# Pool engine in the SSD convolution: small extra engine instructions around the accumulating shift DMAs of each group

A Trainium2 kernel in raw Bass, reviewed for correctness before it was run.

## The reference

~~~python
import math
import jax, jax.numpy as jnp
from jax import lax
import numpy as np
D_MODEL = 2048
BATCH = 1
SEQ = 256
DEPTH = 1
SSM_EXPAND = 2
SSM_D_INNER = SSM_EXPAND * D_MODEL
SSM_HEAD_DIM = 64
SSM_HEADS = SSM_D_INNER // SSM_HEAD_DIM
SSM_GROUPS = 8
SSM_HEADS_PER_GROUP = SSM_HEADS // SSM_GROUPS
SSM_STATE = 128
SSM_CONV = 4
SSM_CHUNK = 256
SSM_CONV_CH = SSM_D_INNER + 2 * SSM_GROUPS * SSM_STATE
ATT_HEAD_DIM = 64
ATT_HEADS = D_MODEL // (2 * ATT_HEAD_DIM)
ATT_QK = 2 * ATT_HEADS * ATT_HEAD_DIM
ATT_V = ATT_HEADS * 2 * ATT_HEAD_DIM
Q_BLOCK = 128
ROPE_THETA = 10000.0
FFN_HIDDEN = (((8 * D_MODEL + 2) // 3 + 255) // 256) * 256
IN_SIZES = (SSM_D_INNER, SSM_CONV_CH, SSM_HEADS, ATT_QK, ATT_QK, ATT_V, D_MODEL, D_MODEL)
IN_TOTAL = sum(IN_SIZES)
NORM_EPS = 1e-6
SUBLN_EPS = 1e-5
kernel_name = "hybrid_gated_ssd_diffattn_swiglu"
def _in_splits():
    out, acc = [], 0
    for n in IN_SIZES[:-1]:
        acc += n
        out.append(acc)
    return out
def rms_norm(x, w, eps):
    xf = x.astype(jnp.float32)
    y = xf * lax.rsqrt(jnp.mean(xf * xf, axis=-1, keepdims=True) + eps)
    return (y * w.astype(jnp.float32)).astype(x.dtype)
def rotary(x, positions):
    half = x.shape[-1] // 2
    inv_freq = ROPE_THETA ** (-jnp.arange(half, dtype=jnp.float32) / half)
    ang = positions.astype(jnp.float32)[:, None] * inv_freq[None, :]
    cos = jnp.cos(ang)[None, :, None, :]
    sin = jnp.sin(ang)[None, :, None, :]
    xf = x.astype(jnp.float32)
    x1, x2 = xf[..., :half], xf[..., half:]
    return jnp.concatenate([x1 * cos - x2 * sin, x2 * cos + x1 * sin], axis=-1).astype(x.dtype)
def causal_depthwise_conv(u, w, b):
    k = w.shape[0]
    out = lax.conv_general_dilated(
        u, w[:, None, :].astype(u.dtype), window_strides=(1,), padding=[(k - 1, 0)],
        dimension_numbers=('NWC', 'WIO', 'NWC'), feature_group_count=u.shape[-1])
    return out + b.astype(u.dtype)
def ssd_chunked(xs, dt, A, Bm, Cm):
    b, s, g, r, p = xs.shape
    n = Bm.shape[-1]
    l = SSM_CHUNK
    pad = (-s) % l
    xdt = xs.astype(jnp.float32) * dt[..., None]
    dA = dt * A
    Bf = Bm.astype(jnp.float32)
    Cf = Cm.astype(jnp.float32)
    if pad:
        xdt = jnp.pad(xdt, ((0, 0), (0, pad), (0, 0), (0, 0), (0, 0)))
        dA = jnp.pad(dA, ((0, 0), (0, pad), (0, 0), (0, 0)))
        Bf = jnp.pad(Bf, ((0, 0), (0, pad), (0, 0), (0, 0)))
        Cf = jnp.pad(Cf, ((0, 0), (0, pad), (0, 0), (0, 0)))
    c = (s + pad) // l
    xdt = xdt.reshape(b, c, l, g, r, p)
    Bc = Bf.reshape(b, c, l, g, n)
    Cc = Cf.reshape(b, c, l, g, n)
    a_cs = jnp.cumsum(jnp.transpose(dA.reshape(b, c, l, g, r), (0, 3, 4, 1, 2)), axis=-1)
    causal = jnp.tril(jnp.ones((l, l), dtype=bool))
    decay_in = jnp.exp(jnp.where(causal, a_cs[..., :, None] - a_cs[..., None, :], -jnp.inf))
    cb = jnp.einsum('bclgn,bcsgn->bgcls', Cc, Bc)
    y_diag = jnp.einsum('bgrcls,bcsgrp->bclgrp', cb[:, :, None] * decay_in, xdt)
    decay_to_end = jnp.transpose(jnp.exp(a_cs[..., -1:] - a_cs), (0, 3, 4, 1, 2))
    states = jnp.einsum('bclgn,bclgrp->bcgrpn', Bc, xdt * decay_to_end[..., None])
    a_tot = jnp.pad(a_cs[..., -1], ((0, 0), (0, 0), (0, 0), (1, 0)))
    t_cs = jnp.cumsum(a_tot, axis=-1)
    chunk_causal = jnp.tril(jnp.ones((c + 1, c + 1), dtype=bool))
    decay_chunk = jnp.exp(jnp.where(chunk_causal, t_cs[..., :, None] - t_cs[..., None, :], -jnp.inf))
    states = jnp.concatenate([jnp.zeros_like(states[:, :1]), states], axis=1)
    states_in = jnp.einsum('bgrzc,bcgrpn->bzgrpn', decay_chunk, states)[:, :-1]
    decay_from_start = jnp.transpose(jnp.exp(a_cs), (0, 3, 4, 1, 2))
    y_off = jnp.einsum('bclgn,bcgrpn->bclgrp', Cc, states_in) * decay_from_start[..., None]
    y = (y_diag + y_off).reshape(b, c * l, g, r, p)
    return y[:, :s]
def mamba2_branch(z, xbc, dt_raw, conv_w, conv_b, dt_bias, a_log, d_skip, norm_w):
    b, s, _ = z.shape
    G, R, P, N = SSM_GROUPS, SSM_HEADS_PER_GROUP, SSM_HEAD_DIM, SSM_STATE
    xbc = jax.nn.silu(causal_depthwise_conv(xbc, conv_w, conv_b))
    xs, Bm, Cm = jnp.split(xbc, [SSM_D_INNER, SSM_D_INNER + G * N], axis=-1)
    xs = xs.reshape(b, s, G, R, P)
    Bm = Bm.reshape(b, s, G, N)
    Cm = Cm.reshape(b, s, G, N)
    dt = jax.nn.softplus(dt_raw.astype(jnp.float32) + dt_bias.astype(jnp.float32)).reshape(b, s, G, R)
    A = -jnp.exp(a_log.astype(jnp.float32)).reshape(G, R)
    y = ssd_chunked(xs, dt, A, Bm, Cm)
    y = y + d_skip.astype(jnp.float32).reshape(G, R)[..., None] * xs.astype(jnp.float32)
    y = y.reshape(b, s, SSM_D_INNER) * jax.nn.silu(z.astype(jnp.float32))
    y = y.reshape(b, s, G, SSM_D_INNER // G)
    y = y * lax.rsqrt(jnp.mean(y * y, axis=-1, keepdims=True) + SUBLN_EPS)
    y = y.reshape(b, s, SSM_D_INNER) * norm_w.astype(jnp.float32)
    return y.astype(z.dtype)
def diff_attention(q, k, v, q_norm_w, k_norm_w, lq1, lk1, lq2, lk2, subln_w, lam_init):
    b, s, _ = q.shape
    H, Dh = ATT_HEADS, ATT_HEAD_DIM
    q = q.reshape(b, s, 2 * H, Dh)
    k = k.reshape(b, s, 2 * H, Dh)
    v = v.reshape(b, s, H, 2 * Dh).astype(jnp.float32)
    pos = jnp.arange(s, dtype=jnp.int32)
    q = rotary(rms_norm(q, q_norm_w, NORM_EPS), pos).astype(jnp.float32)
    k = rotary(rms_norm(k, k_norm_w, NORM_EPS), pos).astype(jnp.float32)
    f = lambda t: t.astype(jnp.float32)
    lam = jnp.exp(jnp.sum(f(lq1) * f(lk1))) - jnp.exp(jnp.sum(f(lq2) * f(lk2))) + lam_init
    scale = Dh ** -0.5
    outs = []
    for i in range(s // Q_BLOCK):
        q0 = i * Q_BLOCK
        kv = q0 + Q_BLOCK
        sc = jnp.einsum('bqhd,bkhd->bhqk', q[:, q0:kv], k[:, :kv]) * scale
        mask = jnp.arange(kv)[None, :] <= (q0 + jnp.arange(Q_BLOCK))[:, None]
        sc = jnp.where(mask, sc, -jnp.inf)
        pr = jax.nn.softmax(sc, axis=-1).reshape(b, H, 2, Q_BLOCK, kv)
        wts = pr[:, :, 0] - lam * pr[:, :, 1]
        outs.append(jnp.einsum('bhqk,bkhe->bqhe', wts, v[:, :kv]))
    o = jnp.concatenate(outs, axis=1)
    o = rms_norm(o, subln_w, SUBLN_EPS) * (1.0 - lam_init)
    return o.reshape(b, s, ATT_V).astype(q.dtype)
def setup_inputs(seed: int = 0) -> dict:
    key = jax.random.key(seed)
    ks = jax.random.split(key, 24)
    f32 = jnp.float32
    L = DEPTH
    def normal(k, shape, scale):
        return jax.random.normal(k, shape, f32) * scale
    dt0 = jnp.exp(jax.random.uniform(ks[5], (L, SSM_HEADS), f32, math.log(1e-3), math.log(1e-1)))
    return {
        'x': normal(ks[0], (BATCH, SEQ, D_MODEL), 1.0),
        'mix_norm_w': 1.0 + normal(ks[1], (L, D_MODEL), 0.02),
        'w_in': normal(ks[2], (L, D_MODEL, IN_TOTAL), D_MODEL ** -0.5),
        'conv_w': normal(ks[3], (L, SSM_CONV, SSM_CONV_CH), SSM_CONV ** -0.5),
        'conv_b': normal(ks[4], (L, SSM_CONV_CH), 0.02),
        'dt_bias': dt0 + jnp.log(-jnp.expm1(-dt0)),
        'a_log': jnp.log(jax.random.uniform(ks[6], (L, SSM_HEADS), f32, 1.0, 16.0)),
        'd_skip': 1.0 + normal(ks[7], (L, SSM_HEADS), 0.02),
        'ssm_norm_w': 1.0 + normal(ks[8], (L, SSM_D_INNER), 0.02),
        'w_ssm_proj': normal(ks[9], (L, SSM_D_INNER, D_MODEL), SSM_D_INNER ** -0.5),
        'q_norm_w': 1.0 + normal(ks[10], (L, ATT_HEAD_DIM), 0.02),
        'k_norm_w': 1.0 + normal(ks[11], (L, ATT_HEAD_DIM), 0.02),
        'lambda_q1': normal(ks[12], (L, ATT_HEAD_DIM), 0.1),
        'lambda_k1': normal(ks[13], (L, ATT_HEAD_DIM), 0.1),
        'lambda_q2': normal(ks[14], (L, ATT_HEAD_DIM), 0.1),
        'lambda_k2': normal(ks[15], (L, ATT_HEAD_DIM), 0.1),
        'subln_w': 1.0 + normal(ks[16], (L, 2 * ATT_HEAD_DIM), 0.02),
        'w_attn_proj': normal(ks[17], (L, ATT_V, D_MODEL), ATT_V ** -0.5),
        'w_out': normal(ks[18], (L, D_MODEL, D_MODEL), D_MODEL ** -0.5),
        'ffn_norm_w': 1.0 + normal(ks[19], (L, D_MODEL), 0.02),
        'w_ffn_gate': normal(ks[20], (L, D_MODEL, FFN_HIDDEN), D_MODEL ** -0.5),
        'w_ffn_up': normal(ks[21], (L, D_MODEL, FFN_HIDDEN), D_MODEL ** -0.5),
        'w_ffn_down': normal(ks[22], (L, FFN_HIDDEN, D_MODEL), FFN_HIDDEN ** -0.5),
    }
def reference(x, mix_norm_w, w_in, conv_w, conv_b, dt_bias, a_log, d_skip, ssm_norm_w, w_ssm_proj,
              q_norm_w, k_norm_w, lambda_q1, lambda_k1, lambda_q2, lambda_k2, subln_w, w_attn_proj,
              w_out, ffn_norm_w, w_ffn_gate, w_ffn_up, w_ffn_down):
    splits = _in_splits()
    for layer in range(DEPTH):
        lam_init = 0.8 - 0.6 * math.exp(-0.3 * layer)
        h = rms_norm(x, mix_norm_w[layer], NORM_EPS)
        proj = jnp.einsum('bsd,dn->bsn', h, w_in[layer])
        z, xbc, dt_raw, q, k, v, g_ssm, g_att = jnp.split(proj, splits, axis=-1)
        y_ssm = mamba2_branch(z, xbc, dt_raw, conv_w[layer], conv_b[layer], dt_bias[layer],
                              a_log[layer], d_skip[layer], ssm_norm_w[layer])
        y_att = diff_attention(q, k, v, q_norm_w[layer], k_norm_w[layer], lambda_q1[layer],
                               lambda_k1[layer], lambda_q2[layer], lambda_k2[layer],
                               subln_w[layer], lam_init)
        b_ssm = jnp.einsum('bse,ed->bsd', y_ssm, w_ssm_proj[layer])
        b_att = jnp.einsum('bse,ed->bsd', y_att, w_attn_proj[layer])
        merged = jax.nn.sigmoid(g_ssm) * b_ssm + jax.nn.sigmoid(g_att) * b_att
        x = x + jnp.einsum('bsd,de->bse', merged, w_out[layer]).astype(x.dtype)
        h = rms_norm(x, ffn_norm_w[layer], NORM_EPS)
        a = jax.nn.silu(jnp.einsum('bsd,df->bsf', h, w_ffn_gate[layer])) * jnp.einsum('bsd,df->bsf', h, w_ffn_up[layer])
        x = x + jnp.einsum('bsf,fd->bsd', a, w_ffn_down[layer]).astype(x.dtype)
    return x
_drawn_inputs = setup_inputs
def setup_inputs(seed=0):
    import zlib
    import numpy as np
    out = dict(_drawn_inputs(seed))
    spreads = {}
    factors = {'conv_b': 4.219,
     'd_skip': 8.0,
     'ssm_norm_w': 5.824,
     'q_norm_w': 6.723,
     'k_norm_w': 7.165,
     'lambda_q2': 8.0,
     'subln_w': 7.018,
     'ffn_norm_w': 4.587}
    for name, (base, spread) in spreads.items():
        noise = np.random.default_rng([zlib.crc32(name.encode()), seed]).standard_normal(out[name].shape)
        drawn = base * np.exp(spread * noise) if base else spread * noise
        out[name] = __import__('jax').numpy.asarray(drawn.astype(out[name].dtype))
    for name, factor in factors.items():
        out[name] = (out[name] * factor).astype(out[name].dtype)
    return out
~~~

## The kernel before

This version passed the check below.

Parts that the change does not touch are left out, as marked.

~~~python
from contextlib import ExitStack, contextmanager
import concourse.bass as bass
import numpy as np
from concourse import mybir
F32 = mybir.dt.float32
F32R = mybir.dt.float32r
BF16 = mybir.dt.bfloat16
ALU = mybir.AluOpType
ACT = mybir.ActivationFunctionType
AX = mybir.AxisListType.X
P = 128
T = 256
TT = T // P
D = 2048
KD = D // P
DI = 2 * D
KI = DI // P
HS = 64
HP = 64
G = 8
HG = HS // G
NS = 128
TAPS = 4
XBC = DI + 2 * G * NS
NA = 16
DH = 64
STARTED = 2
FF = 5632
KF = FF // P
CW = 512
CT = CW // P
UK = 2
RING = 4
LEAD = 4
UPC = KD // UK
WARM_START, WARM_TILE, WARM_UNIT = 8, 12, 0
H_STEPS = ((4, 5), (6,), (7,), (), (), (), (), ())
H_UNITS = ((2, 3), (4, 5), (6,), (7,), (), (), (), ())
X_PIECES = ((0, 1), (1, 2), (2, 4), (4, 6), (6, 8))
FFN_SEVENS = (0, 1)
FFN_PLAIN = 2
FFN_HEAD = ("G0", "G1", "U0", "U1", "G2", "G3", "U2", "U3",
            "g0", "P1A", "g1", "P5A", "g2", "P6A", "g3", "P1B", "P7A", "u0", "P6B", "u1", "P7B", "u2", "P5B", "u3")
FFN_PAIR = ("P2A", "P2B", "g0", "P4A", "g1", "P1A", "P4B", "g2", "P5A", "P1B", "P6A", "g3", "P7A",
            "P3A", "u0", "P6B", "P3B", "u1", "P7B", "u2", "P5B", "u3")
FFN_TAIL = tuple(name for name in FFN_PAIR if name[:2] not in ("P1", "P5", "P6", "P7"))
FFN_DOWN = ("D0", "D1", "D2", "D3")
PRODUCTS = ("P1", "P2", "P3", "P5", "P7", "P6", "P4")
def ring_loads(names):
    return [name for name in names if name[0] != "P" or name[:2] in ("P2", "P3")]
S1, S2, S3, S4 = 0, 1, 2, 3
PROJ_SETS = KI // (2 * UK)
PROJ_SEVENS = (2, 5)
OUT_SETS = KD // (2 * UK)
OUT_ORDER = (0, 2, 1, 3)
OUT_SEVEN = 1
OUT_FIRST = 2 * PROJ_SETS
SEVEN_AT = [g * PROJ_SETS + s for g in range(2) for s in PROJ_SEVENS] + [OUT_FIRST + q * OUT_SETS + OUT_ORDER.index(OUT_SEVEN) for q in range(2)]
MIXED = [(s, n) for s in range(OUT_FIRST + 2 * OUT_SETS) for n in range(len(PRODUCTS) if s in SEVEN_AT else 4)]
PROJ_GROUP = MIXED.index((PROJ_SETS, 0))
OUT_AT = 2 * PROJ_GROUP
MORE = len(SEVEN_AT) * (len(PRODUCTS) - 4)
V_SETS = KD // (2 * UK)
V_SEVEN = 1
V_ORDER = ((0, 2, 1, 3), (0, 1, 2, 3))
VALUES = [(q, at, n) for q in range(2) for at in range(V_SETS) for n in range(len(PRODUCTS) if V_ORDER[q][at] == V_SEVEN else 4)]
V_MORE = 2 * (len(PRODUCTS) - 4)
DOWN_SETS = KF // (2 * UK)
DOWN_ORDER = ((0, 1, 2, 3, 5, 4, 7, 8, 6, 9, 10), (0, 2, 1, 3, 4, 5, 7, 6, 8, 9, 10))
DOWN_SEVENS = ((2, 4, 6), (2, 4, 6))
DOWN_PRODUCTS = ("P1", "P3", "P5", "P2", "P7", "P6", "P4")
DOWN_SLOT = (0, 2, 0, 3, 1, 2, 3)
DOWN = [(g, s, n) for g in range(2) for s in DOWN_ORDER[g] for n in range(len(PRODUCTS) if s in DOWN_SEVENS[g] else 4)]
SUM_OF = {"P5": 1, "P7": 2, "P6": 3, "P4": 4}
FIRST_DOWN = 4 * DOWN_SETS + 3 * len(DOWN_SEVENS[0])
SEVENTH = [(g, s) for g in range(2) for s in DOWN_ORDER[g] if s in DOWN_SEVENS[g]]
COL_Z = 0
COL_X = DI
COL_BC = COL_X + DI
COL_DT = COL_X + XBC
COL_Q = COL_DT + HS
COL_K = COL_Q + D
COL_V = COL_K + D
COL_GS = COL_V + D
COL_GA = COL_GS + D
NORM_EPS = 1e-6
SUBLN_EPS = 1e-5
LAM_INIT = 0.8 - 0.6 * float(np.exp(-0.3 * 0))
MASKED = -1e30
MAX, SUM, INVERSE, RATIO, SQUARES, SCRATCH, RSTD, ATT_COLUMNS = 0, 4, 8, 12, 14, 16, 18, 32
C_ID, C_TRI, C_MASK_SL, C_MASK_QK, C_ROPE = 0, P, 2 * P, 3 * P, 4 * P
C_ALL = C_ROPE + TT * 2 * DH
R_CONV = 2 * (XBC // P)
R_MIX, R_BIAS = 0, KD
R_FFN, R_SSM = R_BIAS + XBC // P, R_BIAS + XBC // P + KD
R_SUB = R_SSM + KI
R_ALL = R_SUB + 1
def constants():
    c = np.zeros((P, C_ALL), np.float32)
    c[:, C_ID:C_ID + P] = np.eye(P, dtype=np.float32)
    row, col = np.arange(P)[:, None], np.arange(P)[None, :]
    c[:, C_TRI:C_TRI + P] = (row <= col)
    c[:, C_MASK_SL:C_MASK_SL + P] = np.where(row <= col, 0.0, MASKED)
    c[:, C_MASK_QK:C_MASK_QK + P] = np.where(col <= row, 0.0, -MASKED)
    half = DH // 2
    inv = np.float32(10000.0) ** (-np.arange(half, dtype=np.float32) / np.float32(half))
    angle = np.arange(T, dtype=np.float32)[:, None] * inv.astype(np.float32)[None, :]
    cos, sin = np.cos(angle).astype(np.float32), np.sin(angle).astype(np.float32)
    for t in range(TT):
        r = slice(t * P, (t + 1) * P)
        at = C_ROPE + t * 2 * DH
        c[:, at:at + 2 * DH] = np.concatenate([cos[r], cos[r], -sin[r], sin[r]], axis=1)
    return c
class Tally:
    def __init__(self):
        self.base, self.n, self.slot, self.more, self.early = 0, 0, 0, 0, 0
    def step(self, k=1):
        self.n += k
        self.slot += k
        return self.base + self.n
    def now(self, k=0):
        return self.base + self.n + k
@contextmanager
def repeat(engine, times, counts):
    before = [t.n for t, _ in counts]
    with engine.Fori(0, times) as i:
        for (t, per), n in zip(counts, before):
            t.base, t.n = i * per + n, 0
        yield i
        for t, per in counts:
            assert t.n == per, (t.n, per)
    for (t, per), n in zip(counts, before):
        t.base, t.n = 0, n + times * per
def layer(nc, x, mix_norm_w, w_in, conv_w, conv_b, dt_bias, a_log, d_skip, ssm_norm_w, w_ssm_proj,
          q_norm_w, k_norm_w, lambda_q1, lambda_k1, lambda_q2, lambda_k2, subln_w, w_attn_proj,
          w_out, ffn_norm_w, w_ffn_gate, w_ffn_up, w_ffn_down, consts, out):
    ctx = ExitStack()
    with ctx:
        base = -(-nc.sbuf_base // 64) * 64
        def at(name, kb, shape, dtype=F32):
            return nc.alloc_sbuf_tensor_at(name, shape, dtype, offset=base + int(kb * 1024))
        def sem(name):
            return ctx.enter_context(nc.semaphore(name))
        w_raw = at("w_raw", 0, [P, RING, UK, CW])
        w_hi = at("w_hi", 16, [P, RING, UK, CW], F32R)
        w_lo = at("w_lo", 32, [P, RING, UK, CW], F32R)
        h_hi = at("h_hi", 48, [P, KD, T], F32R)
        h_lo = at("h_lo", 64, [P, KD, T], F32R)
        x2T_hi = at("x2T_hi", 48, [P, KD, T], F32R)
        x2T_lo = at("x2T_lo", 64, [P, KD, T], F32R)
        ident = at("ident", 80, [P, P])[:]
        cst = at("cst", 80.5, [P, 2 * P])
        tri, mask_sl = cst[:, 0:P], cst[:, P:2 * P]
        ones = at("ones", 81.5, [P, P])
        mask_late = at("mask_late", 195, [P, TT, P])
        taps = at("taps", 82.5, [P, TAPS, XBC // P])
        cols = at("cols", 83.25, [P, P])
        dt_bias_b = at("dt_bias_b", 83.75, [P, HS])
        decay_rate = at("decay_rate", 84, [P, HS])
        d_skip_b = at("d_skip_b", 84.25, [P, HS])
        dt = at("dt", 84.5, [P, TT, HS])
        dA = at("dA", 85, [P, TT, HS])
        neg_acs = at("neg_acs", 85.5, [P, TT, HS])
        small = at("small", 86, [P, 128])
        (x_ss, x_scratch, x_rstd, y_ss, y_scratch, y_scale, x2_sums, x2_scratch, x2_scale, lam_dots, lam_parts) = (
            small[:, TT * n:TT * (n + 1)] for n in range(11))
        minus_lam, subln_scale, x2_more = small[:, 22:23], small[:, 23:24], small[:, 26:28]
        qk_ss, qk_scratch, qk_rstd, power = (small[:, 32 + 16 * n:48 + 16 * n] for n in range(4))
        pool_constants = at("pool_constants", 86.5, [P, 6, 16])
        qk = at("qk", 87, [P, 2, NA, TT, P])
        ya_hi = at("ya_hi", 87, [P, KD, T], F32R)
        ya_lo = at("ya_lo", 103, [P, KD, T], F32R)
        v_all = at("v_all", 119, [P, TT, D])
        bc_row = at("bc_row", 135, [P, TT, 2 * G * NS])
        bc = at("bc", 119, [P, 2 * G, T])
        merge_a = at("merge_a", 151, [P, D // CW, TT, CW])
        sq = at("sq", 167, [P, TT, CW])
        rot_a = at("rot_a", 171, [P, TT, CW])
        rot_b = at("rot_b", 175, [P, TT, CW])
        rope = at("rope", 179, [P, 2, TT, 2, DH])
        qk_row = at("qk_row", 181, [P, 2, 2, TT, P])
        qkT = at("qkT", 185, [P, 2, T])
        prob = at("prob", 187, [P, 2, 3 * P])
        wts = at("wts", 190, [P, 3 * P])
        wtsT = at("wtsT", 191.5, [P, 3 * P])
        o_row = at("o_row", 193, [P, 2, TT, P])
        o_sq = at("o_sq", 198, [P, TT, P])
        att = at("att", 199, [P, 2 * ATT_COLUMNS])
        rows = at("rows", 200, [P, 3, P])
        bcast = at("bcast", 202, [P, 9, HS])
        v_s_hi = at("v_s_hi", 151, [P, 4, UK, P], F32R)
        v_s_lo = at("v_s_lo", 159, [P, 4, UK, P], F32R)
        v_h_sum = at("v_h_sum", 185, [P, 2 * UK, T])
        v_s_sum = at("v_s_sum", 189, [P, 4, UK, P])
        v_row = at("v_row", 185, [P, 2, TT, CW])
        x_row = at("x_row", 119, [P, TT, D])
        rope_in = at("rope_in", 205, [P, TT, 2, DH])
        mask_in = at("mask_in", 206, [P, P])
        yT = at("yT", 87, [P, KI, T])
        y_lo = at("y_lo", 87, [P, KI, T], F32R)
        y_hi = at("y_hi", 119, [P, KI, T], F32R)
        wdt = at("wdt", 167, [P, KD, HS])
        wdt_hi = at("wdt_hi", 171, [P, KD, HS], F32R)
        wdt_lo = at("wdt_lo", 175, [P, KD, HS], F32R)
        decay = at("decay", 167, [P, HG, TT, P])
        y_cols = at("y_cols", 167, [P, CT, T])
        edge = at("edge", 135, [P, TT, HS])
        xdt_end = at("xdt_end", 136, [P, CW])
        after = at("after", 201, [P, P])
        acs_b = at("acs_b", 179, [P, 2, HG // 2, T])
        x_proj = at("x_proj", 187, [P, TT, CW])
        late_taps = at("late_taps", 191, [P, TT, CW])
        one_back = at("one_back", 167, [P, TT, CW])
        three_back = at("three_back", 171, [P, TT, CW])
        taps_b = at("taps_b", 138, [P, TAPS, CW])
        conv_bias_b = at("conv_bias_b", 175, [P, 1, CW])
        y_row = at("y_row", 195, [P, TT, CW])
        xdt = at("xdt", 199, [P, TT, CW])
        z_row = at("z_row", 203, [P, TT, CW])
        bT = at("bT", 147, [P, T])
        cb = at("cb", 148, [P, 3 * P])
        acsT = at("acsT", 185, [HS, T])
        dtT = at("dtT", 200, [HS, T])
        soft = at("soft", 167, [P, 6, TT * HS])
        gate_s = at("gate_s", 167, [P, D // CW, TT, CW])
        m_hi = at("m_hi", 151, [P, KD, T], F32R)
        m_lo = at("m_lo", 167, [P, KD, T], F32R)
        m_row = at("m_row", 199, [P, 2, TT, CW])
        proj_s_hi = at("proj_s_hi", 183, [P, 2, 4, UK, P], F32R)
        proj_s_lo = at("proj_s_lo", 191, [P, 2, 4, UK, P], F32R)
        proj_y_sum = at("proj_y_sum", 199, [P, 2 * UK, T])
        proj_s_sum = at("proj_s_sum", 203, [P, 4, UK, P])
        x2 = at("x2", 183, [P, TT, D])
        out_s_hi = at("out_s_hi", 56, [P, 4, UK, P], F32R)
        out_s_lo = at("out_s_lo", 72, [P, 4, UK, P], F32R)
        out_m_sum = at("out_m_sum", 48, [P, 2 * UK, T])
        out_s_sum = at("out_s_sum", 52, [P, 4, UK, P])
        a_hi = at("a_hi", 87, [P, KF, T], F32R)
        a_lo = at("a_lo", 131, [P, KF, T], F32R)
        gate_f = at("gate_f", 175, [P, TT, CW])
        mids = at("mids", 179, [P, TT, CW])
        x2_sq = at("x2_sq", 87, [P, TT, D])
        s_hi = [at(f"s_hi{s}", kb, [P, 4, UK, P], F32R) for s, kb in enumerate((199, 191))]
        s_lo = [at(f"s_lo{s}", kb, [P, 4, UK, P], F32R) for s, kb in enumerate((203, 195))]
        h_sum = at("h_sum", 103, [P, 2 * UK, T])
        s_sum = at("s_sum", 107, [P, 4, UK, P])
        side_raw = [[at(f"side_raw{s}{n}", kb, [P, UK, CW]) for n, kb in enumerate(places)]
                    for s, places in enumerate(((123, 167, 127), (183, 187, 171)))]
        down_s_hi = at("down_s_hi", 48, [P, 3, 4, UK, P], F32R)
        down_s_lo = at("down_s_lo", 64, [P, 3, 4, UK, P], F32R)
        down_h_sum = at("down_h_sum", 199, [P, 2 * UK, T])
        down_s_sum = at("down_s_sum", 203, [P, 4, UK, P])
        p1_row = at("p1_row", 199, [P, CW])
        v_sum = at("v_sum", 201, [P, CW])
        y_sums = at("y_sums", 203, [P, CW])
        p5_sum = at("p5_sum", 205, [P, CW])
        out_row = at("out_row", 175, [P, 2, TT, CW])
        x2_dram = nc.dram_tensor("x2_scratch", (T, D), F32, kind="Internal").ap()
        acs_dram = nc.dram_tensor("acs_scratch", (HS, T), F32, kind="Internal").ap()
        acc = [ctx.enter_context(nc.psum_tensor(f"acc{p}", [P, 2, CW], F32)) for p in range(2)]
        side = ctx.enter_context(nc.psum_tensor("side", [P, 4, CW], F32))
        raw_in = [sem(f"raw_in{r}") for r in range(RING)]
        hi_ready = sem("hi_ready")
        lo_ready = sem("lo_ready")
        mm_done = sem("mm_done")
        acc_free = [sem(f"acc_free{p}") for p in range(2)]
        const_in, rows_in, bcast_in, tables_in = sem("const_in"), sem("rows_in"), sem("bcast_in"), sem("tables_in")
        ident_ready, norms_in = sem("ident_ready"), sem("norms_in")
        x_in = [sem(f"x_in{n}") for n in range(len(X_PIECES))]
        mix_in, mix_T, mix_ready = sem("mix_in"), sem("mix_T"), sem("mix_ready")
        dve_step, pool_step = sem("dve_step"), sem("pool_step")
        ss_ready, rstd_ready = sem("ss_ready"), sem("rstd_ready")
        side_T, side_hi, side_lo = sem("side_T"), sem("side_hi"), sem("side_lo")
        ones_ready, gate_ready = sem("ones_ready"), sem("gate_ready")
        rows_T, cols_ready = sem("rows_T"), sem("cols_ready")
        lam_sums, lam_exps = sem("lam_sums"), sem("lam_exps")
        taps_in, conv_ready = sem("taps_in"), sem("conv_ready")
        sq_read = sem("sq_read")
        bc_rows_ready, bc_T, x_rows_ready, shift_one = sem("bc_rows_ready"), sem("bc_T"), sem("x_rows_ready"), sem("shift_one")
        bc_first, bc_conv, bc_ready = sem("bc_first"), sem("bc_conv"), sem("bc_ready")
        row_in = [sem(f"row_in{a}") for a in range(2)]
        qk_T, qkT_ready, scores, max_ready = sem("qk_T"), sem("qkT_ready"), sem("scores"), sem("max_ready")
        prob_ready, wts_ready, wts_T, wtsT_ready = sem("prob_ready"), sem("wts_ready"), sem("wts_T"), sem("wtsT_ready")
        pv, o_sums, o_rstd, o_ready, o_T = sem("pv"), sem("o_sums"), sem("o_rstd"), sem("o_ready"), sem("o_T")
        ya_hi_ready, ya_lo_ready, qk_ready = sem("ya_hi_ready"), sem("ya_lo_ready"), sem("qk_ready")
        wdt_in, wdt_hi_ready, wdt_ready, dt_sum, dt_u, dt_exp = (sem(n) for n in (
            "wdt_in", "wdt_hi_ready", "wdt_ready", "dt_sum", "dt_u", "dt_exp"))
        dtT_sum, dtT_ready = sem("dtT_sum"), sem("dtT_ready")
        dA_ready, acs_sum, acs_ready, acs_out = sem("dA_ready"), sem("acs_sum"), sem("acs_ready"), sem("acs_out")
        acs_in = [sem(f"acs_in{h}") for h in range(2)]
        acs_masked, decay_exp, decay_ready = sem("acs_masked"), sem("decay_exp"), sem("decay_ready")
        after_ready, edge_ready, xdt_end_ready, late_ready = (sem(n) for n in ("after_ready", "edge_ready", "xdt_end_ready", "late_ready"))
        bT_ready, cb_sum, cb_ready = sem("bT_ready"), sem("cb_sum"), sem("cb_ready")
# ... lines 294 to 1035 left out
        def _(dve):
# ... lines 1037 to 1207 left out
            def row_maxes(h, b):
                dve.wait_ge(scores, h + 1 + STARTED)
                dve.wait_ge(wts_ready, h + STARTED)
                nc.vector.memset(small[:, 24:25], 0.0)
                late = mask_late[:].rearrange("p q k -> p (q k)")
                for q in range(TT):
# ... lines 1214 to 1713 left out
                dve.wait_ge(s_hi_ready, j + 3)
                nc.vector.tensor_tensor(down_s_lo[:, j], down_s_sum[:], down_s_hi[:, j].bitcast(F32), ALU.subtract).then_inc(s_lo_ready, 1)
                dve.wait_ge(s_lo_ready, j + 3)
            def out_rows(c):
                dve.wait_ge(mm_done, unit.now(-LEAD))
                if c >= 2:
                    dve.wait_ge(out_done[c % 2], 16 * TT)
                cut = slice(c * CW, (c + 1) * CW)
                for t in range(TT):
                    nc.vector.tensor_tensor(out_row[:, c % 2, t], acc[c % 2][:, t], x2[:, t, cut], ALU.add).then_inc(out_ready, 1)
                dve.wait_ge(out_ready, TT * (c + 1))
                nc.vector.sem_inc(acc_free[c % 2], 1)
            def combined(g, part):
                one, other = (slice((2 * g + p) * CW, (2 * g + p + 1) * CW) for p in range(2))
                if part == 0:
                    dve.wait_ge(mm_done, unit.now(-LEAD))
                    dve.wait_ge(p1_ready, FF // CW - 1 + g + 1)
                    link(nc.vector.tensor_tensor(v_sum[:], side[:, 1], p1_row[:], ALU.subtract))
                    link(nc.vector.tensor_tensor(y_sums[:], v_sum[:], side[:, 3], ALU.subtract))
                if part == 1:
                    nc.vector.tensor_tensor(v_sum[:], side[:, 0], v_sum[:], ALU.add)
                    link(nc.vector.tensor_tensor(p5_sum[:], side[:, 0], y_sums[:], ALU.add))
                    nc.vector.sem_inc(mids_free, 1)
                if part == 2:
                    dve.wait_ge(x2_back, 2 * 16 * D // CW + 2 * 16)
                    nc.vector.tensor_tensor(x2[:, 0, one], x2[:, 0, one], p1_row[:], ALU.add)
                    link(nc.vector.tensor_tensor(x2[:, 1, one], x2[:, 1, one], y_sums[:], ALU.subtract))
                if part == 3:
                    nc.vector.tensor_tensor(x2[:, 0, other], x2[:, 0, other], v_sum[:], ALU.add)
                    link(nc.vector.tensor_tensor(x2[:, 1, other], x2[:, 1, other], p5_sum[:], ALU.add))
            for n in range(LEAD, len(DOWN)):
                down_lo(n)
                g, s, m = DOWN[n]
                if s in DOWN_SEVENS[g]:
                    summed = 4 * SEVENTH.index((g, s))
                    if m == 0:
                        dve.wait_ge(raw_in[1], (raw.n + 4 * (g * DOWN_SETS + DOWN_ORDER[g].index(s))) * (16 // RING) + 16)
                        weights_sum(0, 0, 1)
                    if m == 1:
                        dve.wait_ge(weights_summed, summed + 1)
                        weights_sum(1, 1, 2)
                        dve.wait_ge(weights_summed, summed + 2)
                        weights_sum(2, 0, 2)
                    if m == 3:
                        dve.wait_ge(weights_summed, summed + 3)
                        weights_sum(3, 2, 3)
                if n == 7:
                    product_lo(FF // CW - 1)
                for j, (first, last) in enumerate((((0, 1, 0), (0, 1, 2)), ((0, 5, 0), (0, 5, 2)), ((0, 8, 0), (0, 8, 2)))):
                    if (g, s, m) == first:
                        down_sums(j)
                    if (g, s, m) == last:
                        down_sums_lo(j)
                if s == (9, 8)[g] and m == 3:
                    combined(g, 0)
                if s == (10, 9)[g] and m < 3:
                    combined(g, m + 1)
                if n - LEAD in (FIRST_DOWN - 3, FIRST_DOWN - 1):
                    out_rows((n - LEAD - FIRST_DOWN + 3) // 2)
            dve.wait_ge(mm_done, unit.now(-2))
            cut = slice(2 * CW, 3 * CW)
            dve.wait_ge(out_done[0], 16 * TT)
            for t in range(TT):
                nc.vector.tensor_tensor(out_row[:, 0, t], acc[0][:, t], x2[:, t, cut], ALU.add).then_inc(out_ready, 1)
            c = D // CW - 1
            dve.wait_ge(out_done[1], 16 * TT)
            dve.wait_ge(early_rows, 1)
            for first, last in ((0, 0), (0, CW // 2), (CW // 2, CW)):
                t = 1 if last else 0
                if last == CW // 2:
                    dve.wait_ge(mm_done, unit.now(0))
                part = slice(first, last if t else CW)
                nc.vector.tensor_tensor(out_row[:, 1, t, part], acc[1][:, t, part],
                                        x2[:, t, c * CW + first:c * CW + (last if t else CW)], ALU.add).then_inc(out_ready, 1)
        @block.gpsimd
        def _(pool):
            own = Tally()
            def rsqrt(out, mean_of, sums_at, tmp, eps):
                n = sums_at.shape[1]
                nc.gpsimd.tensor_tensor(tmp, sums_at, constant[1 / mean_of][:, 0:n], ALU.mult).then_inc(pool_step, 1)
                pool.wait_ge(pool_step, own.step())
                nc.gpsimd.tensor_tensor(tmp, tmp, constant[eps][:, 0:n], ALU.add).then_inc(pool_step, 1)
                pool.wait_ge(pool_step, own.step())
                return nc.gpsimd.tensor_tensor(out, tmp, power[:, 0:n], ALU.pow)
            pool.wait_ge(ones_ready, 1)
            nc.gpsimd.affine_select(ident, ones[:], [[-1, P]], ALU.is_equal, 0.0, base=0, channel_multiplier=1).then_inc(ident_ready, 1)
            constant = {}
            for n, value in enumerate((1 / D, 1 / DH, 1 / (2 * DH), 1 / CW, NORM_EPS, SUBLN_EPS)):
                constant[value] = pool_constants[:, n]
                nc.gpsimd.memset(constant[value], value)
            nc.gpsimd.memset(power, -0.5).then_inc(pool_step, 1)
            pool.wait_ge(pool_step, own.step())
            for t in range(TT):
                pool.wait_ge(ss_ready, t + 1)
                rsqrt(x_rstd[:, t:t + 1], D, x_ss[:, t:t + 1], x_scratch[:, t:t + 1], NORM_EPS).then_inc(rstd_ready, 1)
            pool.wait_ge(rstd_ready, TT)
            with repeat(pool, 2 * D // CW, [(own, 3)]) as i:
                pool.wait_ge(ss_ready, i + (TT + 1))
                rsqrt(qk_scratch, DH, qk_ss, qk_scratch, NORM_EPS).then_inc(pool_step, 1)
                pool.wait_ge(pool_step, own.step())
                by_tile = "p (t h) -> p t h"
                nc.gpsimd.tensor_tensor(qk_rstd.rearrange(by_tile, t=TT), qk_scratch.rearrange(by_tile, t=TT),
                                        x_rstd.unsqueeze(2).broadcast_to([P, TT, 8]), ALU.mult).then_inc(rstd_ready, 1)
            with repeat(pool, NA // 2, [(own, 4)]) as i:
                for b in range(2):
                    pool.wait_ge(o_sums, i * 2 + (b + 1) + STARTED)
                    n = ATT_COLUMNS * b
                    squares, scratch, rstd = (att[:, n + m:n + m + TT] for m in (SQUARES, SCRATCH, RSTD))
                    rsqrt(rstd, 2 * DH, squares, scratch, SUBLN_EPS).then_inc(o_rstd, 1)
            def tail(g):
                pool.wait_ge(y_squared, g + 1)
                rsqrt(y_scale, CW, y_ss, y_scratch, SUBLN_EPS).then_inc(y_rstd, 1)
            def loads(g):
                for hf in range(2):
                    heads = acs_dram[bass.ds(g * HG + hf * 4, 4), :]
                    pool.dma_start(acs_b[:, hf], heads.partition_broadcast(P)).then_inc(acs_in[hf], 16)
            def taps_load(g):
                ours = conv_w[0][:, bass.ds(g * CW, CW)]
                pool.dma_start(taps_b[:], ours.partition_broadcast(P)).then_inc(taps_in, 16)
                pool.dma_start(conv_bias_b[:], conv_b[:, bass.ds(g * CW, CW)].partition_broadcast(P)).then_inc(taps_in, 16)
            def shifted(target, source, back, landed):
                pool.dma_start(target[back:P], source[0:P - back], accum_op=ALU.add).then_inc(landed, 16)
                pool.dma_start(target[0:back, 1], source[P - back:P, 0], accum_op=ALU.add).then_inc(landed, 16)
            def conv_group(g):
                pool.wait_ge(conv_ready, g + 1)
                shifted(late_taps, three_back, 1, shift_one)
                shifted(x_proj, one_back, 1, shift_one)
                mask = mask_sl.unsqueeze(1).unsqueeze(1).broadcast_to([P, HG // 2, TT, P])
                for hf in range(2):
                    pool.wait_ge(acs_in[hf], g * 16 + 16)
                    blocks = acs_b[:, hf].rearrange("p h (t l) -> p h t l", l=P)
                    nc.gpsimd.tensor_tensor(blocks, blocks, mask, ALU.add).then_inc(acs_masked, 1)
                pool.wait_ge(shift_one, g * 64 + 64)
                shifted(x_proj, late_taps, 2, shift_two)
            def skip(g, first=False):
                by_head = "p (h d) -> p h d"
                pool.wait_ge(xs_ready, g + 1)
                if not first:
                    pool.wait_ge(y_T, g)
                for t in range(TT):
                    last = nc.gpsimd.tensor_tensor(
                        y_row[:, t].rearrange(by_head, d=HP), x_proj[:, t].rearrange(by_head, d=HP),
                        d_skip_b[:, bass.ds(g * HG, HG)].unsqueeze(2).broadcast_to([P, HG, HP]), ALU.mult)
                last.then_inc(skip_ready, 1)
            pool.wait_ge(const_in, 16)
            pool.wait_ge(acs_ready, 2)
            pool.dma_start(acs_dram[:], acsT[:]).then_inc(acs_out, 16)
            taps_load(0)
            pool.wait_ge(acs_out, 16)
            loads(0)
            conv_group(0)
            def next_group(i, first=False):
                pool.wait_ge(decay_exp, i * 2 + 2)
                loads(i + 1)
                taps_load(i + 1)
                skip(i, first)
                tail(i)
                conv_group(i + 1)
            next_group(0, True)
            with repeat(pool, G - 2, [(own, 2)]) as i:
                next_group(i + 1)
            skip(G - 1)
            tail(G - 1)
            pool.wait_ge(x2_ss, 2 * TT)
            nc.gpsimd.tensor_tensor(x2_sums, x2_sums, x2_more, ALU.add).then_inc(pool_step, 1)
            pool.wait_ge(pool_step, own.step())
            rsqrt(x2_scale, D, x2_sums, x2_scratch, NORM_EPS).then_inc(x2_rstd, 1)
            def third_weights_sum(s, i):
                pool.wait_ge(t1_ready, i * 2 + (s + 1))
                row = 2 * UK * FFN_SEVENS[s] + UK
                src = w_ffn_up[0, row * P:(row + UK) * P, bass.ds(i * CW + CW, CW)]
                pool.dma_start(side_raw[s][1][:], src.rearrange("(k p) n -> p k n", p=P), accum_op=ALU.add).then_inc(t3_in[s], 16)
            with repeat(pool, FF // CW - 1, []) as i:
                for s in range(2):
                    third_weights_sum(s, i)
        @block.tensor
        def _(pe):
            unit, pair = Tally(), Tally()
            def rows_unit(p, k0, stat_hi, stat_lo, first, last, seeded=False):
                r = unit.slot % RING
                pe.wait_ge(lo_ready, unit.step())
                for kk in range(UK):
                    for t in range(TT):
                        cut = slice(t * P, (t + 1) * P)
                        for n, (a, w) in enumerate(((stat_hi, w_hi), (stat_hi, w_lo), (stat_lo, w_hi))):
                            done = nc.tensor.matmul(acc[p][:, t], a[:, k0 + kk, cut], w[:, r, kk], start=first and kk == n == 0,
                                                    stop=last and kk == UK - 1 and n == 2, skip_group_check=seeded)
                done.then_inc(mm_done, 1)
            def chunk(p, hi, lo, units=UPC, between=None):
                pe.wait_ge(acc_free[p], pair.now(1))
                for u in range(units):
                    rows_unit(p, u * UK, hi, lo, u == 0, u == units - 1)
                    if between is not None:
                        between(u)
                if p:
                    pair.step()
            def transpose(out_at, in_):
                return nc.tensor.transpose(out_at, in_, ident)
            def keep_warm(times):
                for _ in range(times):
                    nc.tensor.matmul(acc[1][:, 0, 0:P], ones[:], ones[:], start=True, stop=True)
            pe.wait_ge(ones_ready, 1)
            keep_warm(WARM_START)
            pe.wait_ge(ident_ready, 1)
            pe.wait_ge(mix_in, 16)
            nc.tensor.transpose(acc[1][:, 1, 0:KD], rows[R_MIX:R_BIAS, 2], ident[0:KD, 0:KD]).then_inc(mix_T, 1)
            def vector_columns():
                pe.wait_ge(rows_in, 6 * 16)
                nc.tensor.transpose(side[:, 0, 0:R_CONV], rows[0:R_CONV, 0], ident[0:R_CONV, 0:R_CONV])
                nc.tensor.transpose(side[:, 0, R_CONV:2 * R_CONV], rows[0:R_CONV, 1], ident[0:R_CONV, 0:R_CONV])
                nc.tensor.transpose(side[:, 0, 2 * R_CONV:2 * R_CONV + R_ALL], rows[0:R_ALL, 2],
                                    ident[0:R_ALL, 0:R_ALL]).then_inc(rows_T, 1)
            def h_columns(b, t):
                for k in (2 * b, 2 * b + 1):
                    at_col = (k % 2) * T + t * P
                    last = transpose(side[:, b % 4, at_col:at_col + P], x_row[:, t, k * P:(k + 1) * P])
                return last
            def h_transposed(b):
                n = next(n for n, (first, last) in enumerate(X_PIECES) if first <= b < last)
                pe.wait_ge(x_in[n], 16)
                h_columns(b, 0)
                h_columns(b, 1).then_inc(side_T, 1)
            h_transposed(0)
            keep_warm(WARM_TILE)
            h_transposed(1)
            def h_between(u):
                for b in H_UNITS[u]:
                    if b >= 4:
                        pe.wait_ge(side_lo, b - 3)
                    h_transposed(b)
                if u + 1 < UPC:
                    pe.wait_ge(side_lo, u + 2)
            keep_warm(WARM_UNIT)
            pe.wait_ge(side_lo, 1)
            chunk(0, h_hi, h_lo, between=h_between)
            def vectors_between(u):
                if u == 4:
                    vector_columns()
            pe.wait_ge(mix_ready, 1)
            chunk(1, h_hi, h_lo, between=vectors_between)
            with repeat(pe, 3, [(unit, 2 * UPC), (pair, 1)]) as i:
                for c in range(2):
                    chunk(c, h_hi, h_lo)
            def one_product(out_at, hi_of, lo_of, first, last, seeded=False):
                r = unit.slot % RING
                pe.wait_ge(lo_ready, unit.step())
                for kk in range(UK):
                    for n, (a, w) in enumerate(((hi_of(kk), w_hi), (hi_of(kk), w_lo), (lo_of(kk), w_hi))):
                        done = nc.tensor.matmul(out_at, a, w[:, r, kk], start=first and kk == n == 0, stop=last and kk == UK - 1 and n == 2,
                                                skip_group_check=seeded)
                done.then_inc(mm_done, 1)
            def seven_products(order, k, stationary, tables, first=True, last=True):
                def block(n, t):
                    cut = slice(t * P, (t + 1) * P)
                    return [lambda kk, x=x: x[:, k + n * UK + kk, cut] for x in stationary]
                def sums(n):
                    return [lambda kk, s=s: s[:, n, kk] for s in tables]
                for name in order:
                    if name == "P1":
# ... lines 1973 to 2337 left out
def kernel(**inputs):
# ... lines 2339 to 2346 left out
    aps = [nc.dram_tensor(n, a.shape, F32, kind="ExternalInput").ap() for n, a in arrays.items()]
    out = nc.dram_tensor("out", (1, T, D), F32, kind="ExternalOutput").ap()
# ... lines 2349 to 2352 left out
~~~

## The change

Each convolution group on the Pool queue waits for a semaphore and then issues accumulating DMAs that shift the convolution taps by one and two rows. The change puts a one-column Pool `tensor_tensor` between each of these two waits and the DMAs behind it. That instruction reads a constant already in SBUF and writes a spare column `pass_by` of `small` that nothing reads. The aim is to change how the Pool engine comes out of the wait and meets the Vector engine at their shared SBUF port before descriptor generation starts, without touching the data path.

~~~diff
--- before.py
+++ after.py
@@ -164,8 +164,9 @@
         small = at("small", 86, [P, 128])
         (x_ss, x_scratch, x_rstd, y_ss, y_scratch, y_scale, x2_sums, x2_scratch, x2_scale, lam_dots, lam_parts) = (
             small[:, TT * n:TT * (n + 1)] for n in range(11))
         minus_lam, subln_scale, x2_more = small[:, 22:23], small[:, 23:24], small[:, 26:28]
+        pass_by = small[:, 28:29]
         qk_ss, qk_scratch, qk_rstd, power = (small[:, 32 + 16 * n:48 + 16 * n] for n in range(4))
         pool_constants = at("pool_constants", 86.5, [P, 6, 16])
         qk = at("qk", 87, [P, 2, NA, TT, P])
         ya_hi = at("ya_hi", 87, [P, KD, T], F32R)
@@ -1835,16 +1836,18 @@
                 pool.dma_start(target[back:P], source[0:P - back], accum_op=ALU.add).then_inc(landed, 16)
                 pool.dma_start(target[0:back, 1], source[P - back:P, 0], accum_op=ALU.add).then_inc(landed, 16)
             def conv_group(g):
                 pool.wait_ge(conv_ready, g + 1)
+                nc.gpsimd.tensor_tensor(pass_by, constant[NORM_EPS][:, 0:1], constant[NORM_EPS][:, 0:1], ALU.add)
                 shifted(late_taps, three_back, 1, shift_one)
                 shifted(x_proj, one_back, 1, shift_one)
                 mask = mask_sl.unsqueeze(1).unsqueeze(1).broadcast_to([P, HG // 2, TT, P])
                 for hf in range(2):
                     pool.wait_ge(acs_in[hf], g * 16 + 16)
                     blocks = acs_b[:, hf].rearrange("p h (t l) -> p h t l", l=P)
                     nc.gpsimd.tensor_tensor(blocks, blocks, mask, ALU.add).then_inc(acs_masked, 1)
                 pool.wait_ge(shift_one, g * 64 + 64)
+                nc.gpsimd.tensor_tensor(pass_by, constant[NORM_EPS][:, 0:1], constant[NORM_EPS][:, 0:1], ALU.add)
                 shifted(x_proj, late_taps, 2, shift_two)
             def skip(g, first=False):
                 by_head = "p (h d) -> p h d"
                 pool.wait_ge(xs_ready, g + 1)
~~~

## The check

The check is the build for the chip, then a run in the instruction-level simulator with its race detector on. The run must end, and the outputs must be finite and agree with the reference within bounds. The ways it can end:

A. it passes
B. a data race: two accesses to the same memory (SBUF, PSUM or DRAM) that nothing orders, a PSUM bank conflict among them
C. a semaphore race: a wait that different increments can meet, or an increment or clear that is not ordered with a wait and can change what the wait sees
D. deadlock or hang: instructions wait on each other for ever, whether the build finds the cycle, the simulator stops, or the run times out
E. NaN or inf turns up in an output or on the way
F. wrong values: finite, but they differ from the reference by more than the check allows
G. a read of memory that was never written or still holds another tile's data, or an access out of bounds
H. the build refuses the kernel: no space, an operand or instruction that the hardware rules do not allow, or a check of the builder such as low-precision accumulation
I. the chip stops the program with an error

## The review, before the run

**Ordering of `pass_by` with itself (least trust).** `conv_group` runs for g = 0 to 7, so 16 instructions now write `small[:, 28:29]`. None carries `then_inc`.

- From the second write of group g to the first write of group g+1, the order is closed. `next_group` runs `tail(i)` in between, and its `rsqrt` does `.then_inc(pool_step, 1)` followed by `pool.wait_ge(pool_step, own.step())`. An increment attached to a later Pool compute instruction covers the earlier compute ones. The old code already relies on this: only the last memset, of `power`, signals for the six constants.
- From the first to the second write inside one group, no semaphore closes the order. Between them stand two mask adds that raise `acs_masked`, which Pool does not wait on here, and `pool.wait_ge(shift_one, g * 64 + 64)`, which counts DMA completions only.
- What remains is one engine's program order for a write after a write. The Trainium skill's "GPSIMD Engine Reference" says each Q7 core serves its own 16 partitions and takes its instructions in turn. The hazard it names is reading partitions that another core wrote. Here both writes have the same partitions and the same value (1e-6 + 1e-6), and no instruction shown reads the column.
- This is a fault only if the detector demands a semaphore for a same-engine write after write. The visible code has no unsynchronised example of that on Pool or DVE, so it stays the main risk.

**Other users of the column.** The eleven two-column slices cover columns 0–21. `minus_lam` is 22, `subln_scale` is 23, the DVE memset uses 24, and `x2_more` is 26–27. `qk_ss` starts at 32. Column 28 is free in everything shown. `small` covers 86 to 86.5 KB and no visible tile overlaps it; `pool_constants` starts at 86.5 KB. Lines left out could index `small` directly, which is a small residual risk.

**The read.** `constant[NORM_EPS]` is a key of the dictionary, filled at the start of the Pool block. It is memset before `nc.gpsimd.memset(power, -0.5).then_inc(pool_step, 1)`, and Pool waits on that increment. Nothing writes `pool_constants` again: 6 × 16 × 4 = 384 bytes, ending before `qk` at 87 KB. So the read is neither unwritten nor stale.

**Gating of the DMAs.** `pool.wait_ge(conv_ready, g + 1)` still precedes both `shifted(..., shift_one)` calls in the Pool stream. The `shift_one` wait still precedes `shifted(x_proj, late_taps, 2, shift_two)`. The DMAs do not touch `pass_by`, so they need not wait for the new instruction to complete.

**Counts.**
- `shift_one`: two `shifted` calls, two DMAs each, 16 per DMA, gives 64 per group against `g * 64 + 64`. Unchanged.
- `acs_masked` still rises by 2 per group.
- `pool_step`: `tail` contributes 2 steps, and the new instructions call no `own.step()`. `repeat(pool, G - 2, [(own, 2)])` therefore still meets its assertion.

**Deadlock.** The new instructions wait on nothing and signal nothing, so no cycle can form. They are 16 one-column operations, and contention with DVE over the shared port only delays them.

**Legality.** Output and both inputs are `[P, 1]` fp32 in SBUF, starting at partition 0. `rsqrt` for `x_rstd` already issues Pool `tensor_tensor` at this width with a `[:, 0:n]` slice of a constant. PSUM is not involved. Both inputs being the same access pattern is only a repeated read.

**Numerics.** 2e-6 is finite and goes to a dead column. `late_taps`, `x_proj`, `acs_b` and everything downstream receive the same operations in the same order, so the outputs should match the previous version's, which passed.

**Timing.** The shift DMAs start slightly later. Their consumers wait on `shift_one` and `shift_two`, not on elapsed time.

Chances: A 0.70, B 0.22, C 0.02, D 0.01, E 0.01, F 0.01, G 0.01, H 0.02, I 0.00.

Forecast: A.

## The result

The version failed with a data race.

~~~text
RaceCondition: Single-core race (core 0)
WRITE(small_68) without proper synchronization with prior op WRITE(small_68) which is Pool instruction #105, but this WRITE is only synchronized with Pool instructions through #99.
Prior Instruction I-7594 :  PL TensorTensor wait:S[conv_ready]>=1 out=[dt.float32@small_68_set+28:[[128, 128], [1, 1]]] in=[dt.float32@pool_constants_69_set+64:[[96, 128], [1, 1]], dt.float32@pool_constants_69_set+64:[[96, 128], [1, 1]]] op=AluOpType.add 
Current Instruction I-7604 :  PL TensorTensor wait:S[shift_one]>=64 out=[dt.float32@small_68_set+28:[[128, 128], [1, 1]]] in=[dt.float32@pool_constants_69_set+64:[[96, 128], [1, 1]], dt.float32@pool_constants_69_set+64:[[96, 128], [1, 1]]] op=AluOpType.add 
~~~

## The repair

A later version passed the same check. Against the failing version:

~~~diff
--- before.py
+++ after.py
@@ -159,19 +159,18 @@
         decay_rate = at("decay_rate", 84, [P, HS])
         d_skip_b = at("d_skip_b", 84.25, [P, HS])
         dt = at("dt", 84.5, [P, TT, HS])
         dA = at("dA", 85, [P, TT, HS])
         neg_acs = at("neg_acs", 85.5, [P, TT, HS])
         small = at("small", 86, [P, 128])
         (x_ss, x_scratch, x_rstd, y_ss, y_scratch, y_scale, x2_sums, x2_scratch, x2_scale, lam_dots, lam_parts) = (
             small[:, TT * n:TT * (n + 1)] for n in range(11))
         minus_lam, subln_scale, x2_more = small[:, 22:23], small[:, 23:24], small[:, 26:28]
-        pass_by = small[:, 28:29]
         qk_ss, qk_scratch, qk_rstd, power = (small[:, 32 + 16 * n:48 + 16 * n] for n in range(4))
         pool_constants = at("pool_constants", 86.5, [P, 6, 16])
         qk = at("qk", 87, [P, 2, NA, TT, P])
         ya_hi = at("ya_hi", 87, [P, KD, T], F32R)
         ya_lo = at("ya_lo", 103, [P, KD, T], F32R)
         v_all = at("v_all", 119, [P, TT, D])
         bc_row = at("bc_row", 135, [P, TT, 2 * G * NS])
         bc = at("bc", 119, [P, 2 * G, T])
         merge_a = at("merge_a", 151, [P, D // CW, TT, CW])
@@ -1830,30 +1829,30 @@
                     pool.dma_start(acs_b[:, hf], heads.partition_broadcast(P)).then_inc(acs_in[hf], 16)
             def taps_load(g):
                 ours = conv_w[0][:, bass.ds(g * CW, CW)]
                 pool.dma_start(taps_b[:], ours.partition_broadcast(P)).then_inc(taps_in, 16)
                 pool.dma_start(conv_bias_b[:], conv_b[:, bass.ds(g * CW, CW)].partition_broadcast(P)).then_inc(taps_in, 16)
             def shifted(target, source, back, landed):
                 pool.dma_start(target[back:P], source[0:P - back], accum_op=ALU.add).then_inc(landed, 16)
                 pool.dma_start(target[0:back, 1], source[P - back:P, 0], accum_op=ALU.add).then_inc(landed, 16)
             def conv_group(g):
-                pool.wait_ge(conv_ready, g + 1)
-                nc.gpsimd.tensor_tensor(pass_by, constant[NORM_EPS][:, 0:1], constant[NORM_EPS][:, 0:1], ALU.add)
-                shifted(late_taps, three_back, 1, shift_one)
-                shifted(x_proj, one_back, 1, shift_one)
-                mask = mask_sl.unsqueeze(1).unsqueeze(1).broadcast_to([P, HG // 2, TT, P])
-                for hf in range(2):
+                mask = mask_sl.unsqueeze(1).broadcast_to([P, HG // 2, P])
+                for hf, (ready, count) in enumerate(((conv_ready, g + 1), (shift_one, g * 64 + 64))):
+                    blocks = acs_b[:, hf].rearrange("p h (t l) -> p h t l", l=P)
                     pool.wait_ge(acs_in[hf], g * 16 + 16)
-                    blocks = acs_b[:, hf].rearrange("p h (t l) -> p h t l", l=P)
-                    nc.gpsimd.tensor_tensor(blocks, blocks, mask, ALU.add).then_inc(acs_masked, 1)
-                pool.wait_ge(shift_one, g * 64 + 64)
-                nc.gpsimd.tensor_tensor(pass_by, constant[NORM_EPS][:, 0:1], constant[NORM_EPS][:, 0:1], ALU.add)
-                shifted(x_proj, late_taps, 2, shift_two)
+                    nc.gpsimd.tensor_tensor(blocks[:, :, 0], blocks[:, :, 0], mask, ALU.add)
+                    pool.wait_ge(ready, count)
+                    nc.gpsimd.tensor_tensor(blocks[:, :, 1], blocks[:, :, 1], mask, ALU.add).then_inc(acs_masked, 1)
+                    if hf == 0:
+                        shifted(late_taps, three_back, 1, shift_one)
+                        shifted(x_proj, one_back, 1, shift_one)
+                    else:
+                        shifted(x_proj, late_taps, 2, shift_two)
             def skip(g, first=False):
                 by_head = "p (h d) -> p h d"
                 pool.wait_ge(xs_ready, g + 1)
                 if not first:
                     pool.wait_ge(y_T, g)
                 for t in range(TT):
                     last = nc.gpsimd.tensor_tensor(
                         y_row[:, t].rearrange(by_head, d=HP), x_proj[:, t].rearrange(by_head, d=HP),
                         d_skip_b[:, bass.ds(g * HG, HG)].unsqueeze(2).broadcast_to([P, HG, HP]), ALU.mult)
~~~

## Which parts matter

Each of these was run through the same check:

- only the part of the repair at lines 1839 to 1850 (from `pool.wait_ge(conv_ready, g + 1)`) of the failing version: passed the check

## Why

**The fault.** The change adds one instruction to `conv_group` twice: `nc.gpsimd.tensor_tensor(pass_by, constant[NORM_EPS][:, 0:1], constant[NORM_EPS][:, 0:1], ALU.add)`. Both copies write column 28 of `small`, and neither carries `then_inc`. The message shows these two: the prior one waits on `S[conv_ready]>=1`, the current one on `S[shift_one]>=64`. With `g + 1` and `g * 64 + 64`, those counts belong to `conv_group(0)`.

**Why nothing orders the pair.** Between the two writes the Pool queue holds these steps.

- Four accumulating DMAs are issued that raise `shift_one` by 4 × 16 = 64. They do not touch `pass_by`, and they are not gated on its completion, so their landing does not prove that the first write is finished.
- Two waits on `acs_in[hf]` follow. They count the DMAs of `loads(0)`, which were issued before the first write.
- Two mask adds raise `acs_masked`. Such an increment could cover the earlier write, but Pool does not wait on it here, nor on anything shown that depends on it.
- `pool.wait_ge(shift_one, g * 64 + 64)` counts only the four DMAs.

Pool therefore reaches the second write with no completion evidence for the first. The checker does not accept the engine's program order as such evidence.

**The numbers in the message.** The prior write is Pool #105, and the knowledge ends at #99. If DMA starts count as Pool instructions and waits do not, the five issued just before `conv_group(0)` (one to `acs_dram`, two in `taps_load(0)`, two in `loads(0)`) are #100 to #104. Then #99 is the last `rsqrt` result of the attention loop, which raises `o_rstd`. This fits the gap of six but is an inference. The chain by which #99 became known runs through lines that are left out.

**Later pairs.** From the second write of one group to the first of the next, `tail(i)` waits on `pool_step`, raised by a later Pool instruction. That pair looks closed. The pair inside every later group has the same gap as the reported one. The run stopped at the first report, so neither is shown by a run.

**The repair.** The part at `conv_group` alone passed the check, so removing the line `pass_by = small[:, 28:29]` has nothing to do with the fault. Within that part, deleting the two writes to `pass_by` removes the race. The version before the change had neither write and passed, so the rearranged mask adds are not needed for the check.

The rearrangement instead puts useful work in the place of the dead write. Each mask add is split into `blocks[:, :, 0]` and `blocks[:, :, 1]`, and the second half follows the wait on `conv_ready` or `shift_one`. The halves are disjoint, so no two of these adds in a group write the same bytes. `acs_masked` still rises by 2 per group, raised by the later half. The DMAs still stand behind the same waits.

This is a cure: the pair of writes that the checker reported is gone. Two other fixes fit the evidence. One gives the second write its own column. The other lets the first write raise `pool_step`, has Pool wait with `own.step()` before the second, and raises the `repeat` count from 2 to 3. Both are not run.

## On a chip

Harm on a chip is unlikely. Both instructions store the same 2e-6 in a column that no line shown reads, so either order leaves the same bytes, and the Trainium skill's "GPSIMD Engine Reference" names as its hazard a read of partitions that another core wrote, while here each core writes its own partitions both times. This rests on the code and that page; no run on a chip is shown.

## The review in hindsight

The review found the right pair, worked out that `acs_masked` and `shift_one` do not order it, and gave B 0.22, but forecast A. The step that went wrong begins "What remains is one engine's program order for a write after a write." It then weighed the hazard that a skill page describes for the chip, the equal values and the unread column as mitigation, and left the checker's rule open. The detector reported the pair although both writes store the same value.

It also noted that "The visible code has no unsynchronised example of that on Pool or DVE". That absence was evidence for B. In the same block, `rsqrt` writes `tmp`, executes `pool.wait_ge(pool_step, own.step())`, and only then lets the next Pool instruction read and rewrite `tmp`. The update of `x2_sums` is followed by the same wait. The kernel pays a semaphore between these dependent Pool instructions, and the two new lines had none between them.

Its reasoning on the pair across groups, the column, the counts and the DMA gating stands.

## What to carry to other kernels

Between the two writes, look for an explicit drain or a wait on an increment attached to the first write or to a later compute instruction of that engine; an increment on a nop or `sem_inc` that no such wait or drain precedes is no sign of completion, and a wait on DMA completions that do not depend on the write does not count. If the surrounding code puts a semaphore between every dependent pair on that engine, a new pair without one should be taken as a likely failure.
